# A change to a kernel

A Trainium2 kernel in Tile. Each change is traced through the code before it is run; then its result is given, and at the end why.

## The inputs

From the reference program:

~~~python
D_MODEL = 1024
BATCH = 1
SEQ = 1024
DEPTH = 1
DEC_BATCH = 8
DEC_SEQ = 16
PAST_LEN = 1024
CHUNK = 64
Q_BLOCK = 128
HG_HEADS = 4
HG_DK = 128
HG_DV = 128
MLA_HEADS = 4
MLA_NOPE = 128
MLA_ROPE = 64
MLA_V = 128
Q_LORA = 384
KV_LORA = 256
ROPE_THETA = 10000.0
MLA_SCALE = (MLA_NOPE + MLA_ROPE) ** -0.5
MIX_WIDTH = HG_HEADS * HG_DV + MLA_HEADS * MLA_V
IN_WIDTH = 2 * HG_HEADS * HG_DK + 2 * HG_HEADS * HG_DV + Q_LORA + KV_LORA + MLA_ROPE
D_FF = 2816
CONV_W = 3
EPS = 1e-6
kernel_name = 'hymba_hgrn2_mla_convglu_adaln_stream_step'
_drawn_inputs = setup_inputs
def setup_inputs(seed: int = 0) -> dict:
    key = jax.random.key(seed)
    ks = jax.random.split(key, 26)
    D = D_MODEL
    L = DEPTH
    def nrm(k, shape, scale):
        return jax.random.normal(k, shape, jnp.float32) * scale
    return {
        'x_prompt': nrm(ks[0], (BATCH, SEQ, D), 1.0),
        'x_sample': nrm(ks[1], (DEC_BATCH, DEC_SEQ, D), 1.0),
        'c_prompt': nrm(ks[2], (BATCH, D), 1.0),
        'c_sample': nrm(ks[3], (DEC_BATCH, D), 1.0),
        'cache_kv_latent': nrm(ks[4], (L, DEC_BATCH, PAST_LEN, KV_LORA), 1.0),
        'cache_k_rope': nrm(ks[5], (L, DEC_BATCH, PAST_LEN, MLA_ROPE), 1.0),
        'state_hgrn': nrm(ks[6], (L, DEC_BATCH, HG_HEADS, HG_DK, HG_DV), 0.5),
        'state_ffn_conv': nrm(ks[7], (L, DEC_BATCH, CONV_W - 1, D_FF), 1.0),
        'w_ada': nrm(ks[8], (L, D, 6 * D), 0.5 * D ** -0.5),
        'b_ada': nrm(ks[9], (L, 6 * D), 0.01),
        'norm_mix_gain': 1.0 + nrm(ks[10], (L, D), 0.02),
        'w_in': nrm(ks[11], (L, D, IN_WIDTH), D ** -0.5),
        'hg_lb_logits': nrm(ks[12], (L + 1, HG_HEADS * HG_DK), 0.1),
        'hg_norm_gain': 1.0 + nrm(ks[13], (L, HG_DV), 0.02),
        'mla_q_norm_gain': 1.0 + nrm(ks[14], (L, Q_LORA), 0.02),
        'mla_kv_norm_gain': 1.0 + nrm(ks[15], (L, KV_LORA), 0.02),
        'w_uq': nrm(ks[16], (L, Q_LORA, MLA_HEADS * (MLA_NOPE + MLA_ROPE)), Q_LORA ** -0.5),
        'w_uk': nrm(ks[17], (L, KV_LORA, MLA_HEADS, MLA_NOPE), KV_LORA ** -0.5),
        'w_uv': nrm(ks[18], (L, KV_LORA, MLA_HEADS, MLA_V), KV_LORA ** -0.5),
        'w_out': nrm(ks[19], (L, MIX_WIDTH, D), MIX_WIDTH ** -0.5),
        'norm_ffn_gain': 1.0 + nrm(ks[20], (L, D), 0.02),
        'w_up': nrm(ks[21], (L, D, 2 * D_FF), D ** -0.5),
        'conv_w': nrm(ks[22], (L, CONV_W, D_FF), CONV_W ** -0.5),
        'conv_b': nrm(ks[23], (L, D_FF), 0.01),
        'w_down': nrm(ks[24], (L, D_FF, D), D_FF ** -0.5),
        'final_norm_gain': 1.0 + nrm(ks[25], (D,), 0.02),
    }
def setup_inputs(seed=0):
    import zlib
    import numpy as np
    out = dict(_drawn_inputs(seed))
    spreads = {}
    factors = {'cache_kv_latent': 5.074,
     'cache_k_rope': 8.0,
     'norm_mix_gain': 2.996,
     'hg_norm_gain': 8.0,
     'mla_q_norm_gain': 8.0,
     'mla_kv_norm_gain': 3.011,
     'w_uq': 2.827,
     'w_uk': 3.138,
     'norm_ffn_gain': 8.876,
     'conv_b': 37.322,
     'final_norm_gain': 7.757}
    for name, (base, spread) in spreads.items():
        noise = np.random.default_rng([zlib.crc32(name.encode()), seed]).standard_normal(out[name].shape)
        drawn = base * np.exp(spread * noise) if base else spread * noise
        out[name] = __import__('jax').numpy.asarray(drawn.astype(out[name].dtype))
    for name, factor in factors.items():
        out[name] = (out[name] * factor).astype(out[name].dtype)
    return out
~~~

## The kernel

This version passes the check below. Parts that the changes do not touch are left out, as marked.

~~~python
import math
from contextlib import ExitStack
from itertools import chain
import numpy as np
import concourse.bacc as bacc
import concourse.bass as bass
import concourse.tile as tile
from concourse import mybir
from concourse.bass_utils import run_bass_kernel_spmd
F32 = mybir.dt.float32
F32R = mybir.dt.float32r
U8 = mybir.dt.uint8
AF = mybir.ActivationFunctionType
ALU = mybir.AluOpType
AX = mybir.AxisListType
P = 128
DM = 1024
SEQ = 1024
NB = 8
DS = 16
NSMP = NB * DS
T = SEQ + NSMP
PAST = 1024
HH = 4
QL = 384
KVL = 256
ROPE = 64
DFF = 2816
NFF = DFF // P
EPS = 1e-6
SCALE = (128 + 64) ** -0.5
HSCALE = 128 ** -0.5
KT = DM // P
TG = 384
NTG = 3
NT = T // P
HALF = T // 4
EXT = 2 + SEQ + NB * (DS + 2)
CV = EXT - 2
NEG = -3.0e38
SH1, SC1, G1, SH2, SC2, G2 = range(6)
ADA_BLOCKS = (
    [((SC1, i), (SH1, i)) for i in range(8)]
    + [((G1, 2 * i), (G1, 2 * i + 1)) for i in range(4)]
    + [((SC2, i), (SH2, i)) for i in range(8)]
    + [((G2, 2 * i), (G2, 2 * i + 1)) for i in range(4)]
)
V_BADA = 0
V_GMIX = 48
V_GFFN = 56
V_GFIN = 64
V_QG = 72
V_KVG = 75
V_HGG = 77
V_LB = 78
V_CW = 86
V_CB = 152
NV = 174
FB11, FB22, FB21, FT1, FT2, FT3, FT4 = range(7)
LEVELS = (0, 1, 2, 4, 8, 16)
def _masks():
    m = np.zeros((P, len(LEVELS), 32), np.float32)
    s = np.arange(P) % 32
    t = np.arange(32)
    for i, h in enumerate(LEVELS):
        if h == 0:
            ok = s[:, None] == t[None, :]
        else:
            ok = (
                (s[:, None] // (2 * h) == t[None, :] // (2 * h))
                & ((s[:, None] // h) % 2 == 0)
                & ((t[None, :] // h) % 2 == 1)
            )
        m[:, i] = ok
    return m
def _rope_tables():
    half = ROPE // 2
    inv = (10000.0 ** (-np.arange(half) / half)).astype(np.float32)
    pos = np.concatenate([np.arange(SEQ), np.tile(PAST + np.arange(DS), NB)]).astype(np.float32)
    ang = (pos[None, :] * inv[:, None]).astype(np.float32)
    cos = np.cos(ang.astype(np.float64)).astype(np.float32)
    sin = np.sin(ang.astype(np.float64)).astype(np.float32)
    return np.tile(cos, (4, 1)), np.concatenate([-sin, sin, -sin, sin], 0)
# ... lines 84 to 98 left out
    def unit(a):
        return a.reshape(a.shape[0] // P, P, a.shape[1]).transpose(1, 0, 2)
    def cols(a, o, n=P):
        return unit(a[:, o:o + n])
# ... lines 103 to 128 left out
    def ch(a):
        return a.reshape(-1, P).T
# ... lines 131 to 146 left out
OUTS = {
# ... lines 148 to 172 left out
class Layer:
    def __init__(self, tc, I, O, ctx):
        self.tc, self.nc, self.I, self.O = tc, tc.nc, I, O
        e = ctx.enter_context
        self.cp = e(tc.tile_pool(name="cp", bufs=1))
        self.pp = e(tc.tile_pool(name="pp", bufs=1, space=bass.MemoryType.PSUM))
        self.dp = e(tc.tile_pool(name="dp", bufs=1, space=bass.MemoryType.DRAM))
        self.wp = e(tc.tile_pool(name="wp", bufs=1))
        self.up = e(tc.tile_pool(name="up", bufs=1))
        self.n = 0
        self.slabs = {}
        self.bg, self.slow = [], []
    def name(self, s):
        self.n += 1
        return f"{s}{self.n}"
    def u(self, shape=(P, T), dt=F32, s="u"):
        return self.up.tile(list(shape), dt, tag="u", bufs=24, name=self.name(s))
    def b(self, shape=(P, T), dt=F32, s="b"):
        return self.up.tile(list(shape), dt, tag="b", bufs=12, name=self.name(s))
    def s(self, shape, dt=F32):
        return self.up.tile(list(shape), dt, tag="s", bufs=6, name=self.name("s"))
    def t(self, n=1, k="t"):
        return self.up.tile([P, n], F32, tag="t", bufs=12, name=self.name(k))
    def ps(self, tag="mm"):
        return self.pp.tile([P, 512], F32, tag=tag, bufs=4, name=self.name(tag))
    def w(self, shape, dt=F32):
        return self.wp.tile(list(shape), dt, tag="w", bufs=7, name=self.name("w"))
    def slab(self, kind, i, dt):
        if (kind, i, dt) not in self.slabs:
            self.slabs.pop((kind, i, F32 if dt == F32R else F32R), None)
            n = self.name(kind)
            if kind == "W":
                t = self.wp.tile([P, DM], dt, tag="w", bufs=7, name=n)
            else:
                t = self.up.tile([P, T if kind == "U" else EXT], dt, tag=kind.lower(), bufs=24 if kind == "U" else 12, name=n)
            self.slabs[kind, i, dt] = t
        return self.slabs[kind, i, dt]
    def U(self, i, n=T):
        return self.slab("U", i, F32R)[:, :n]
    def B(self, i, n=T, dt=F32):
        return self.slab("B", i, dt)[:, :n]
    def W(self, i, dt=F32R, n=DM):
        return self.slab("W", i, dt)[:, :n]
    def const(self, shape, dt=F32):
        return self.cp.tile(list(shape), dt, name=self.name("c"))
    def step(self, n):
        for _ in range(n):
            self.advance(self.bg)
        for _ in range(2):
            self.advance(self.slow)
    def advance(self, gens):
        for g in list(gens):
            if next(g, self) is self:
                gens.remove(g)
    def drain(self, gens=None):
        while gens or (gens is None and self.bg):
            self.advance(gens or self.bg)
    def wload(self, src, shape, eng=None, new=None):
        nc = self.nc
        w = new or self.w
        raw, hi, lo = w(shape), w(shape, F32R), w(shape, F32R)
# ... lines 234 to 242 left out
        return hi, lo
    def split(self, hi, lo, raw):
        self.nc.scalar.copy(hi, raw)
        self.nc.vector.tensor_sub(lo, raw, hi.bitcast(F32))
    def mm3(self, out, w, x, start, stop):
        mm = self.nc.tensor.matmul
        mm(out, lhsT=w[0], rhs=x[0], start=start, stop=False)
        mm(out, lhsT=w[0], rhs=x[1], start=False, stop=False)
        mm(out, lhsT=w[1], rhs=x[0], start=False, stop=stop)
    def rstd(self, r, v, l):
        nc = self.nc
        nc.scalar.activation(l, v, AF.Ln)
        nc.scalar.activation(r, l, AF.Exp, scale=-0.5)
        nc.vector.tensor_mul(l, r, r)
        nc.vector.scalar_tensor_tensor(l, v, -0.5, l, op0=ALU.mult, op1=ALU.mult)
        nc.vector.scalar_tensor_tensor(r, l, 1.5, r, op0=ALU.add, op1=ALU.mult)
    def ms(self, v, sq, n, tag="bg"):
        nc = self.nc
        w = sq.shape[-1]
        for o in range(0, w, 512):
            m = min(512, w - o)
            p = self.ps(tag)
            nc.tensor.matmul(p[:, :m], lhsT=self.ones, rhs=sq[:, o:o + m], start=True, stop=True)
            nc.vector.tensor_scalar(v[:, o:o + m], p[:, :m], 1.0 / n, EPS, op0=ALU.mult, op1=ALU.add)
    def explog(self):
        self.tc.keep_in_program_order(self.nc.scalar.preload_act_table_set("natural_log_exp_and_others"))
    def constants(self):
        nc, I = self.nc, self.I
        self.vec = self.const([P, NV])
        cst = self.const([P, 2 * P + 24])
        self.ident, self.ones = cst[:, :P], cst[:, P:2 * P]
        self.sel, self.of4, self.of2 = cst[:, 2 * P:2 * P + 18], cst[:, 2 * P + 18:2 * P + 22], cst[:, 2 * P + 22:]
        self.msk = self.const([P, len(LEVELS), 32], U8)
        self.mod = self.const([P, 6, KT, 9])
# ... lines 277 to 284 left out
        self.xs = [self.b(s="x") for _ in range(KT)]
# ... lines 286 to 290 left out
    def prepare(self):
        nc, I = self.nc, self.I
# ... lines 293 to 300 left out
        V = self.vec
# ... lines 302 to 316 left out
    def masks(self):
        mf = self.s([P, len(LEVELS), 32])
        self.nc.sync.dma_start(mf, self.I["msk"])
        self.nc.vector.tensor_copy(self.msk, mf)
    def ada_load(self, b, new=None):
        w = [(new or self.u)([P, 4, 256], s="wa") for _ in range(2)]
        for i in range(2):
            self.nc.sync.dma_start(w[i], self.I["w_ada"][b, :, 4 * i:4 * i + 4])
        return w
    def ada_mm(self, part, sc, w, first, last):
        for half in range(2):
            for j in range(4):
                self.nc.tensor.matmul(
                    part[32 * j:32 * j + 32, :256], lhsT=sc[:, 4 * half + j], rhs=w[half][:, j],
                    start=first and half == 0, stop=last and half == 1, tile_position=(0, 32 * j),
                )
    def ada_out(self, part, bs):
        nc = self.nc
        n = len(bs)
# ... lines 336 to 338 left out
        res = self.ps("bg")
# ... lines 340 to 352 left out
    def ada(self, b, w):
        part = self.ps("bg")
        self.ada_mm(part, self.sc[0], w, True, True)
        yield from self.ada_out(part, (b,))
    def ada_rest(self):
        for b in range(8, 24, 2):
            part = None
            for i in range(2):
                w = self.ada_load(b + i, self.b)
                yield
                part = part or self.ps("bg")
                self.ada_mm(part, self.sc[i], w, i == 0, i == 1)
            yield from self.ada_out(part, (b, b + 1))
    def smod(self, m, i):
        return self.mod[:, m, i, 1:9].unsqueeze(2).to_broadcast([P, NB, DS])
    def modulate(self, t, kt, sc, sh, lo, hi):
        nc = self.nc
        n = min(hi, SEQ) - lo
        if n > 0:
            nc.scalar.activation(t[:, :n], t[:, :n], AF.Identity, bias=self.mod[:, sh, kt, 0:1], scale=self.mod[:, sc, kt, 0:1])
        if hi > SEQ:
            v = t[:, n:].rearrange("p (b t) -> p b t", t=DS)
            nc.vector.tensor_mul(v, v, self.smod(sc, kt))
            nc.vector.tensor_add(v, v, self.smod(sh, kt))
    def front(self):
        nc, I = self.nc, self.I
        cs = [slice(TG * g, TG * g + TG) for g in range(NTG)]
        xs = self.xs
        h = self.h = [(self.u(dt=F32R, s="hh"), self.u(dt=F32R, s="hl")) for _ in range(KT)]
        r = {}
        def load(g):
            for kt in range(KT):
                nc.sync.dma_start(xs[kt][:, cs[g]], I["x"][kt, :, cs[g]])
        def weight(src, shape, new):
            raw, hi, lo = [f(shape, t) for f, t in zip(new, (F32, F32R, F32R))]
            nc.sync.dma_start(raw, src)
            def convert(eng, between=None):
                nc.scalar.copy(hi, raw)
                if between:
                    between()
                eng.tensor_sub(lo, raw, hi.bitcast(F32))
            return (hi, lo), convert
        def stats(g):
            c = cs[g]
            p = self.ps("bg")
# ... lines 398 to 416 left out
        def prep(kt, g):
            lo, hi = TG * g, min(TG * g + TG, SEQ)
            x, sc, sh = xs[kt], self.mod[:, SC1, kt, 0:1], self.mod[:, SH1, kt, 0:1]
            c = slice(lo, hi)
            nc.vector.scalar_tensor_tensor(x[:, c], x[:, c], sc, r[g][:, :hi - lo], op0=ALU.mult, op1=ALU.mult)
            nc.scalar.activation(h[kt][0][:, c], x[:, c], AF.Identity, bias=sh)
            nc.vector.scalar_tensor_tensor(h[kt][1][:, c], x[:, c], sh, h[kt][0][:, c].bitcast(F32), op0=ALU.add, op1=ALU.subtract)
            if hi < TG * g + TG:
                c = slice(SEQ, T)
                nc.vector.tensor_mul(x[:, c], x[:, c], r[g][:, hi - lo:])
                self.modulate(x[:, c], kt, SC1, SH1, SEQ, T)
                self.split(h[kt][0][:, c], h[kt][1][:, c], x[:, c])
        w, u = self.w, self.u
        W, wa = [], []
        banks = []
        def mult_u(i, kt, g, bank=None):
            w, b = W[i][0], bank or banks[i]
            self.mm3(b[:, :TG], (w[0][:, kt], w[1][:, kt]), (h[kt][0][:, cs[g]], h[kt][1][:, cs[g]]), kt == 0, kt == KT - 1)
        def mult_v(kt, j, bank):
            c = slice(P * j, P * j + P)
            w = W[3 + kt // 4][0]
            self.mm3(bank[:, :256], (h[kt][0][:, c], h[kt][1][:, c]), (w[0][:, kt % 4], w[1][:, kt % 4]), kt == 0, kt == KT - 1)
        def unit_w(j):
            W.append(weight(I["w_in"][j], [P, KT, P], (w, w, w)))
        def half_w(i, new):
            W.append(weight(I["w_hi"][0, :, 4 * i:4 * i + 4], [P, 4, 256], new))
# ... lines 443 to 458 left out
            banks += [self.ps("mm") for _ in range(4)] + [self.ps("bg") for _ in range(2)]
# ... lines 460 to 471 left out
                def us():
                    for i in range(2 if kt < 1 else 3):
                        for k in range(0 if i == 2 and kt == 1 else kt, kt + 1):
                            mult_u(i, k, 0)
                def vs_(n):
                    for k in range(0 if n == 2 else n, n + 1):
                        for j in range(3):
                            mult_v(k, j, banks[3 + j])
# ... lines 480 to 496 left out
        def out_u(i, g, bank):
            if i == 2:
                nc.scalar.mul(outs[i][:, cs[g]], bank[:, :TG], HSCALE)
            else:
                nc.scalar.copy(outs[i][:, cs[g]], bank[:, :TG])
        def out_v(j, bank):
            for i in range(2):
                nc.scalar.copy(vs[i][:, j], bank[:, P * i:P * i + P])
# ... lines 505 to 509 left out
            b = [self.ps("mm") for _ in range(3)]
# ... lines 511 to 523 left out
                p = self.ps("mm")
# ... lines 525 to 528 left out
    def fill(self):
        while self.queue and len(self.ahead) < 2:
            self.ahead.append(self.wload(*self.queue.pop(0)))
    def next_weight(self):
        self.fill()
        w = self.ahead.pop(0)
        self.fill()
        return w
    def unit(self, j, scale=None, steps=4, new=None):
        nc = self.nc
        w = self.next_weight()
# ... lines 540 to 551 left out
        return o
    def vpair(self, pr, steps=3):
        nc = self.nc
        ws = [self.next_weight() for _ in range(2)]
# ... lines 556 to 568 left out
    def hgrn(self, hd, hf, hg, hq, v):
        nc, I = self.nc, self.I
# ... lines 571 to 585 left out
        A = self.s([P, NT, 32])
        AF_ = self.b([P, NT, P], s="AF")
        nc.gpsimd.memset(AF_, 0.0)
        for li, h in enumerate(LEVELS + (32,)):
# ... lines 590 to 592 left out
            else:
                X = self.b(s="X")
                def vw(a, i):
                    return a[:, :ns].rearrange("p (n two h) -> p n two h", two=2, h=h)[:, :, i]
# ... lines 597 to 612 left out
            pb = self.ps("bg")
# ... lines 614 to 635 left out
        X = self.b([P, 8, 2, 64], s="X")
        def half(a, i):
            return a[:, :SEQ].rearrange("p (j c t) -> p j c t", c=2, t=64)[:, :, i]
# ... lines 639 to 649 left out
        pb = self.ps("bg")
# ... lines 651 to 661 left out
            pb = self.ps("bg")
# ... lines 663 to 666 left out
        S = self.b([P, 8, P], s="S")
        for o in range(0, 8, 4):
            pb = self.ps("bg")
# ... lines 670 to 683 left out
        pu = [self.ps("bg") for _ in range(2)]
# ... lines 685 to 691 left out
        pb = self.ps("bg")
# ... lines 693 to 699 left out
        ot, sq = self.b(s="ot"), self.b(s="sq")
# ... lines 701 to 703 left out
            pb = self.ps("bg")
# ... lines 705 to 720 left out
            p = self.ps("bg")[:, :TG]
# ... lines 722 to 729 left out
    def phase_b(self):
        self.mix = [self.dp.tile([P, T], F32, name=self.name("mix")) for _ in range(8)]
# ... lines 732 to 749 left out
        acc, sq = self.b(s="acc"), self.b(s="sq")
# ... lines 751 to 778 left out
    def latent_q(self, cq):
        yield from self.normed(cq, V_QG, QL)
        for t in cq:
            hi, lo = self.u(dt=F32R, s="cqh"), self.u(dt=F32R, s="cql")
            self.split(hi, lo, t)
            self.cqs.append((hi, lo))
            yield
    def latent_kv(self, lat):
        nc = self.nc
        yield from self.normed(lat, V_KVG, KVL)
        for j, t in enumerate(lat):
            nc.scalar.dma_start(self.O["lat_o"][j], t)
            hi, lo = self.b([P, SEQ], F32R, s="lh"), self.b([P, SEQ], F32R, s="ll")
            self.split(hi, lo, t[:, :SEQ])
            nc.gpsimd.tensor_copy(self.lat_s[:, j], t[:, SEQ:])
            self.lats.append((hi, lo))
            yield
    def rope_k(self, kp):
        nc = self.nc
        yield from self.rope(kp, self.b)
        nc.scalar.dma_start(self.O["kpe_o"], kp[:ROPE])
        self.kph, self.kpl = self.b([P, SEQ], F32R, s="kh"), self.b([P, SEQ], F32R, s="kl")
        self.split(self.kph, self.kpl, kp[:, :SEQ])
        nc.scalar.copy(self.kp_s, kp[:, SEQ:])
        yield
# ... lines 804 to 821 left out
        nc, I, V = self.nc, self.I, self.vec
# ... lines 823 to 832 left out
        lat.append(self.unit(15, steps=2, new=self.b))
        lat.append(self.unit(16, steps=2, new=self.b))
# ... lines 835 to 842 left out
        order = (4, 0, 1, 2, 3, 5)
# ... lines 844 to 886 left out
    def keys(self, pr):
        nc = self.nc
        K = []
# ... lines 890 to 901 left out
        V = []
# ... lines 903 to 917 left out
        for p, _ in pieces:
# ... lines 919 to 936 left out
        nc, mm = self.nc, self.nc.tensor.matmul
# ... lines 938 to 966 left out
            pb = self.ps("bg")
# ... lines 968 to 981 left out
        po = self.ps("bg")
# ... lines 983 to 994 left out
    def sample_mla(self):
        nc, I, mm = self.nc, self.I, self.nc.tensor.matmul
# ... lines 997 to 1000 left out
            p = self.ps("bg")
# ... lines 1002 to 1006 left out
        p = self.ps("bg")
# ... lines 1008 to 1010 left out
        for pr in range(NB // 2):
# ... lines 1012 to 1041 left out
            pb = self.ps("bg")
# ... lines 1043 to 1046 left out
                ps.append(self.ps("bg"))
# ... lines 1048 to 1068 left out
            PT = self.u([P, NT, P], s="PT")
            for o in range(0, NT, 4):
                m = min(4, NT - o)
                pb = self.ps("bg")
# ... lines 1073 to 1077 left out
            po = self.ps("bg")
# ... lines 1079 to 1085 left out
            pb = self.ps("bg")
# ... lines 1087 to 1094 left out
        pb = self.ps("bg")
# ... lines 1096 to 1103 left out
    def phase_c(self):
# ... lines 1105 to 1107 left out
        for pr in range(2):
            K, V = self.keys(pr)
# ... lines 1110 to 1123 left out
        self.values(soft[0], soft[1], self.weights_t(soft[1], soft[2]), soft[3])
    def sumsq(self, acc, x, first, eng=None):
        nc = self.nc
        eng = eng or nc.gpsimd
        if first:
            nc.scalar.activation(acc, x, AF.Square)
        else:
            sq = self.s([P, TG])
            nc.scalar.activation(sq, x, AF.Square)
            eng.tensor_add(acc, acc, sq)
    def out_weights(self):
        nc = self.nc
        while self.queue and not self.ahead:
            i = self.n_out % 2
            self.n_out += 1
            raw, hi, lo = [a.rearrange("p (k n) -> p k n", n=P) for a in (self.W(5 + i, F32), self.W(2 * i), self.W(2 * i + 1))]
            nc.sync.dma_start(raw, self.I["w_out"][self.queue.pop(0)])
            with self.tc.high_priority():
                nc.scalar.copy(hi, raw)
                nc.vector.tensor_sub(lo[:, :7], raw[:, :7], hi[:, :7].bitcast(F32))
                nc.gpsimd.tensor_sub(lo[:, 7:], raw[:, 7:], hi[:, 7:].bitcast(F32))
            self.ahead.append((hi, lo))
    def mixed(self, hf, ms):
        nc = self.nc
        n = 2 * HALF
        for k in range(0, KT, 2):
            raw, hi, lo = self.u([P, 2, n], s="mr"), self.u([P, 2, n], F32R, s="mh"), self.u([P, 2, n], F32R, s="ml")
            for i in range(2):
                nc.sync.dma_start(raw[:, i], self.mix[k + i][:, n * hf:n * hf + n])
            self.split(hi, lo, raw)
            ms += [(hi[:, i], lo[:, i]) for i in range(2)]
            yield
    def x2_slab(self, hf, k):
        if hf == 1 and k > 1:
            if k not in self.x2_more:
                self.x2_more[k] = self.u([P, 2, 2 * HALF], s="x2")
            return self.x2_more[k]
        return self.B((4, 6)[hf] + k).rearrange("p (two n) -> p two n", two=2)
    def proj_out(self, hf, ms, steps):
        nc = self.nc
        n = 2 * HALF
        base = n * hf
        st = self.B((10, 8)[hf]).rearrange("p (two n) -> p two n", two=2)
        acc, sq = st[:, 0], st[:, 1]
        self.x2_more, kept = {}, self.kept
        order = ((0, 1, 2, 3, 4, 5, 6, 7), (6, 7, 0, 1, 2, 3, 4, 5))[hf]
        for i, d in enumerate(order):
            x2 = self.x2_slab(hf, d % 4)[:, d // 4]
            nc.sync.dma_start(x2, self.I["x"][d, :, base:base + n])
            if hf and i < 2:
                w = kept[i]
            else:
                w = self.ahead.pop(0)
            if i < KT - 1 if hf == 0 else i:
                self.out_weights()
            self.kept = self.kept[-1:] + [w]
            for c in (slice(0, HALF), slice(HALF, n)):
                p = self.ps()
                for k in range(KT):
                    self.mm3(p[:, :HALF], (w[0][:, k], w[1][:, k]), [a[:, c] for a in ms[k]], k == 0, k == KT - 1)
                self.residual(x2[:, c], p, d, base + c.start, G1)
                self.step(steps)
            nc.scalar.dma_start(self.x2d[d][:, base:base + n], x2)
            nc.scalar.activation(sq if i else acc, x2, AF.Square)
            if i:
                nc.vector.tensor_add(acc, acc, sq)
        return acc
    def form_slabs(self, hf):
        if hf == 0:
            s = [self.U(i) for i in range(14)]
        else:
            s = [self.U(i) for i in range(14, 20)] + [self.B(i, T, F32R) for i in range(4, 8)] + [self.U(i) for i in range(20, 24)]
        s = [a.rearrange("p (k n) -> p k n", n=HALF) for a in s]
        order = (FB11, FB21, FB22, FT1, FT2, FT4, FT3)
        return {f: (s[2 * i], s[2 * i + 1]) for i, f in enumerate(order)}
    def norm2(self, hf, acc, forms):
        nc = self.nc
        n = 2 * HALF
        base = n * hf
        rv = self.B((11, 3)[hf]).rearrange("p (two n) -> p two n", two=2)
        r, v = rv[:, 0], rv[:, 1]
        for i in range(2):
            c = slice(HALF * i, HALF * i + HALF)
            p = self.ps("bg")[:, :HALF]
            nc.tensor.matmul(p, lhsT=self.ones, rhs=acc[:, c], start=True, stop=True)
            nc.vector.tensor_scalar(v[:, c], p, 1.0 / DM, EPS, op0=ALU.mult, op1=ALU.add)
        yield
        self.rstd(r, v, acc if hf == 0 else self.B(2, n))
        yield
        xs = [self.x2_slab(hf, k) for k in range(4)]
        forms.update(self.form_slabs(hf))
        if hf == 0:
            bs = [self.B(i).rearrange("p (k n) -> p k n", n=HALF) for i in range(4)]
        else:
            bs = [self.B(2).rearrange("p (k n) -> p k n", n=HALF)] + [self.u([P, 4, HALF], s="nb") for _ in range(3)]
        b12, b11, b22, b21 = bs
        for k in (2, 3, 0, 1):
            x = xs[k]
            nc.vector.tensor_mul(x, x, r.unsqueeze(1).to_broadcast([P, 2, n]))
            for i, outs in enumerate(((b12, b11), (b22, b21))):
                d = k + 4 * i
                for c, o in enumerate(outs):
                    lo = base + HALF * c
                    m = max(0, min(HALF, SEQ - lo))
                    nc.scalar.activation(o[:, k, :m], x[:, i, HALF * c:HALF * c + m], AF.Identity, bias=self.mod[:, SH2, d, 0:1], scale=self.mod[:, SC2, d, 0:1])
                    if m < HALF:
                        y, z = [a.rearrange("p (b t) -> p b t", t=DS) for a in (x[:, i, HALF * c + m:HALF * c + HALF], o[:, k, m:])]
                        nc.gpsimd.tensor_mul(z, y, self.smod(SC2, d))
                        nc.gpsimd.tensor_add(z, z, self.smod(SH2, d))
            yield
        def split(f, x):
            self.split(*forms[f], x)
        split(FB11, b11)
        yield
        split(FB21, b21)
        yield
        nc.vector.tensor_sub(b11, b12, b11)
        split(FB22, b22)
        yield
        nc.vector.tensor_sub(b12, b22, b12)
        nc.vector.tensor_sub(b22, b22, b11)
        split(FT1, b11)
        yield
        split(FT2, b22)
        nc.vector.tensor_sub(b21, b21, b22)
        yield
        split(FT4, b21)
        yield
        split(FT3, b12)
        yield
    def residual(self, x2, p, d, lo, m):
        nc = self.nc
        n = x2.shape[-1]
        k = min(n, SEQ - lo)
        nc.vector.scalar_tensor_tensor(x2[:, :k], p[:, :k], self.mod[:, m, d, 0:1], x2[:, :k], op0=ALU.mult, op1=ALU.add)
        if k < n:
            t = self.tmp()
            nc.vector.tensor_mul(t.rearrange("p (b t) -> p b t", t=DS), p[:, k:n].rearrange("p (b t) -> p b t", t=DS), self.smod(m, d))
            (nc.gpsimd if m == G1 else nc.vector).tensor_add(x2[:, k:], x2[:, k:], t)
    def phase_d(self):
        self.x2d = [self.dp.tile([P, T], F32, name=self.name("x2d")) for _ in range(KT)]
        self.forms = {}, {}
        ms0, ms1 = [], []
        self.drain([self.mixed(0, ms0)])
        self.bg = [chain(*self.bg, self.mixed(1, ms1))]
        acc0 = self.proj_out(0, ms0, 2)
        self.drain()
        self.drain(self.slow) if self.slow else None
        self.bg.append(self.norm2(0, acc0, self.forms[0]))
        for _ in range(6):
            self.advance(self.bg)
        acc1 = self.proj_out(1, ms1, 1)
        self.drain()
        self.prep = self.prepare_up(0)
        self.pieces = [next(self.prep) for _ in range(7)]
        self.drain([self.norm2(1, acc1, self.forms[1])])
    def prepare_up(self, j):
        nc, I = self.nc, self.I
        a, v = [self.B(i, DM).rearrange("p (k n) -> p k n", n=P) for i in (10, 11)]
        nc.sync.dma_start(a, I["w_up"][j, 0])
        nc.sync.dma_start(v, I["w_up"][j, 1])
        yield
        def form(i, x):
            t = self.W(i).rearrange("p (two k n) -> p two k n", two=2, n=P)
            self.split(t[:, 0], t[:, 1], x)
            return t[:, 0], t[:, 1]
        hi, lo = [self.W(i).rearrange("p (k n) -> p k n", n=P) for i in (0, 1)]
        self.split(hi, lo, a)
        yield [(hi[:, :4], lo[:, :4]), (hi[:, 4:], lo[:, 4:])]
        s1 = self.slab("B", 9, F32)[:, T // 2:T // 2 + 512].rearrange("p (k n) -> p k n", n=P)
        nc.vector.tensor_add(s1, v[:, :4], v[:, 4:])
        nc.vector.tensor_sub(v[:, :4], a[:, :4], v[:, :4])
        nc.vector.tensor_sub(a[:, :4], s1, a[:, :4])
        yield form(2, a[:, :4])
        yield form(3, s1)
        yield form(4, v[:, :4])
        yield form(5, v[:, 4:])
        nc.vector.tensor_sub(a[:, 4:], a[:, 4:], a[:, :4])
        yield form(6, a[:, 4:])
    def tmp(self):
        return self.s([P, P])
    def ffn(self):
        nc = self.nc
        self.gd = [self.dp.tile([P, T], F32, name=self.name("gd")) for _ in range(NFF)]
        sin, sout = self.s([P, NFF, NB, 2]), self.s([P, NFF, 9, 2])
        nc.sync.dma_start(sin, self.I["st_c"])
        for j in range(NFF):
            self.up_pair(j, sin, sout)
        nc.scalar.dma_start(self.O["cv_o"], sout)
        self.down()
    def up_pair(self, j, sin, sout):
        nc, V = self.nc, self.vec
        e = self.slab("B", (1, 3)[j % 2], F32)
        c, v = self.slab("B", 2, F32), self.B(0 if j < NFF - 1 else 1)
        nc.gpsimd.memset(e[:, :2], 0.0)
        nc.gpsimd.tensor_copy(self.seqs(e, 2)[:, :, :2], sin[:, j])
        (_, (a11, a12), s2, s1, s3, a22, s4) = self.pieces
        nxt = self.prepare_up(j + 1) if j + 1 < NFF else iter(())
        self.pieces = [next(nxt, None)]
        X, Y, W = {}, {}, {}
        p1, u3 = [self.slab("B", i, F32)[:, :T // 2].rearrange("p (h n) -> p h n", h=2) for i in (8, 9)]
        u2 = self.slab("B", 8, F32)[:, T // 2:T].rearrange("p (h n) -> p h n", h=2)
        def mult(acc, w, f, h, start, stop):
            hi, lo = self.forms[h][f]
            out = acc[h][:, :HALF]
            for k in range(4):
                for i, (l, x) in enumerate(((w[0], hi), (w[0], lo), (w[1], hi))):
                    nc.tensor.matmul(out, lhsT=l[:, k], rhs=x[:, k], start=start and k == 0 and i == 0, stop=stop and k == 3 and i == 2, skip_group_check=True)
        def snap(t, h):
            nc.scalar.copy(t[:, h], X[h][:, :HALF])
        def put_a(s, acc, h, i):
            lo = 2 * HALF * h + HALF * i
            hi = min(lo + HALF, SEQ)
            nc.vector.tensor_add(e[:, 2 + lo:2 + hi], s[:, h, :hi - lo], acc[h][:, :hi - lo])
            if hi - lo < HALF:
                x, y = [q.rearrange("p (b t) -> p b t", t=DS) for q in (s[:, h, hi - lo:], acc[h][:, hi - lo:HALF])]
                nc.vector.tensor_add(self.seqs(e, 2)[:, :, 2:], x, y)
        def do_p1(h):
            X[h] = self.ps("mm")
            mult(X, a11, FB11, h, True, True)
            snap(p1, h)
        def do_p2(h):
            Y[h] = self.ps("bg")
            mult(Y, a12, FB21, h, True, True)
            put_a(p1, Y, h, 1)
        def do_p6(h):
            mult(X, s2, FT2, h, False, True)
            snap(u2, h)
        def do_p5(h):
            W[h] = self.ps("bg")
            mult(W, s1, FT1, h, True, True)
        def do_p7(h):
            mult(X, s3, FT3, h, False, True)
            snap(u3, h)
            o = 2 * HALF * h
            nc.vector.tensor_add(v[:, o:o + HALF], u3[:, h], W[h][:, :HALF])
        def do_p4(h):
            mult(X, a22, FT4, h, False, True)
            o = 2 * HALF * h + HALF
            nc.scalar.copy(v[:, o:o + HALF], X[h][:, :HALF])
        def do_p3(h):
            mult(W, s4, FB22, h, False, True)
            put_a(u2, W, h, 0)
        steps = (do_p1, do_p2, do_p6, do_p5, do_p7, do_p4, do_p3)
        def more():
            self.pieces.append(next(nxt, None))
        if j in (0, NFF - 1):
            for h in range(2):
                for f in steps:
                    f(h)
            for _ in range(5):
                more()
        else:
            for i, f in enumerate(steps):
                for h in range(2):
                    f(h)
                if i >= 2:
                    more()
        nc.gpsimd.tensor_copy(sout[:, j, :NB], e[:, SEQ:SEQ + 18 * 8].rearrange("p (n c) -> p n c", c=18)[:, :, :2])
        nc.gpsimd.tensor_copy(sout[:, j, NB], e[:, EXT - 2:])
        w = [V[:, V_CW + NFF * i + j:V_CW + NFF * i + j + 1] for i in range(3)]
        nc.scalar.activation(c[:, :CV], e[:, :CV], AF.Identity, bias=V[:, V_CB + j:V_CB + j + 1], scale=w[0])
        for i in (1, 2):
            nc.vector.scalar_tensor_tensor(c[:, :CV], e[:, i:i + CV], w[i], c[:, :CV], op0=ALU.mult, op1=ALU.add)
        nc.scalar.activation(c[:, :CV], c[:, :CV], AF.Gelu)
        nc.vector.tensor_mul(v[:, :SEQ], v[:, :SEQ], c[:, :SEQ])
        vs = v[:, SEQ:].rearrange("p (b t) -> p b t", t=DS)
        nc.vector.tensor_mul(vs, vs, self.seqs(c, 2)[:, :, :DS])
        nc.scalar.dma_start(self.gd[j], v)
        more()
    def down(self):
        nc, I, V = self.nc, self.I, self.vec
        LAST = 2
        count = 0
        def two(a):
            return a[:, :896].rearrange("p (two n) -> p two n", two=2)
        wraw = [self.B(10, DM), self.B(11, DM)] + [self.W(i, F32) for i in range(4)]
        graw = [self.B(0, 896)] + [self.W(i, F32, 896) for i in (4, 5)]
# ... lines 1402 to 1423 left out
            pd = [self.ps("bg" if d < 4 else "mm") for d in range(KT - 1)]
            def mult(d, j, w, g):
                self.mm3(pd[d][:, :n], [a[:, P * d:P * d + P] for a in w], g, j == 0, j == NFF - 1)
# ... lines 1427 to 1434 left out
            pd.append(self.ps("mm"))
# ... lines 1436 to 1461 left out
        self.drain()
    def seqs(self, a, o):
        return a[:, SEQ + o:SEQ + o + NB * (DS + 2)].rearrange("p (b t) -> p b t", t=DS + 2)
    def pool_d(self, c):
        return (1, 2, 4) if c.start == 0 else () if c.stop == T else (1, 2, 3, 5, 6, 7)
    def final(self, c, x2, parts, v, r):
        nc = self.nc
        last = c.start == 0
# ... lines 1470 to 1487 left out
def body(tc, I, O):
    with ExitStack() as ctx:
        L = Layer(tc, I, O, ctx)
        L.constants()
        L.phase_b()
        L.phase_c()
        L.phase_d()
        L.ffn()
def kernel(**inputs):
    arrays = layout(inputs)
    nc = bacc.Bacc("TRN2", target_bir_lowering=False, num_devices=1)
    I = {k: nc.dram_tensor(f"in_{k}", a.shape, mybir.dt.from_np(a.dtype), kind="ExternalInput").ap() for k, a in arrays.items()}
    O = {k: nc.dram_tensor(f"out_{k}", list(s), F32, kind="ExternalOutput").ap() for k, s in OUTS.items()}
    with tile.TileContext(nc) as tc:
        body(tc, I, O)
    r = run_bass_kernel_spmd(nc, [{f"in_{k}": a for k, a in arrays.items()}], core_ids=[0])
    return unlayout({k: r.results[0][f"out_{k}"] for k in OUTS})
~~~

## The check

Each version is built for the chip and then run in the instruction-level simulator with its race detector on. The run must end, and the outputs must be finite and agree with the reference within bounds. A version can fail by a data race, a semaphore race, a deadlock, NaN or inf, wrong values, a read of memory that it has not written, or a refusal by the build. The simulator fills memory that was never written with NaN and refuses most reads of bytes that still belong to an earlier tile. Tile gives a tile its slot at its first write; tiles of one tag take their slots in the order in which the code first writes them, while other ready work may be reordered; a deadlock over slots is found when the kernel is built.

## Change 1, to the kernel above

~~~diff
--- before.py
+++ after.py
@@ -1,5 +1,5 @@
 import math
-from contextlib import ExitStack
+from contextlib import ExitStack, nullcontext
 from itertools import chain
 import numpy as np
 import concourse.bacc as bacc
@@ -56,7 +56,7 @@
 V_CW = 86
 V_CB = 152
 NV = 174
-FB11, FB22, FB21, FT1, FT2, FT3, FT4 = range(7)
+FB11, FB22, FB21, FT1, FT2, FT3, FT4, FB12 = range(8)
 LEVELS = (0, 1, 2, 4, 8, 16)
 def _masks():
     m = np.zeros((P, len(LEVELS), 32), np.float32)
@@ -1155,6 +1155,8 @@
             yield
     def x2_slab(self, hf, k):
         if hf == 1 and k > 1:
+            if k == 3:
+                return self.B(4).rearrange("p (two n) -> p two n", two=2)
             if k not in self.x2_more:
                 self.x2_more[k] = self.u([P, 2, 2 * HALF], s="x2")
             return self.x2_more[k]
@@ -1166,6 +1168,7 @@
         st = self.B((10, 8)[hf]).rearrange("p (two n) -> p two n", two=2)
         acc, sq = st[:, 0], st[:, 1]
         self.x2_more, kept = {}, self.kept
+        v = self.B(3, 2 * n)[:, n:] if hf else None
         order = ((0, 1, 2, 3, 4, 5, 6, 7), (6, 7, 0, 1, 2, 3, 4, 5))[hf]
         for i, d in enumerate(order):
             x2 = self.x2_slab(hf, d % 4)[:, d // 4]
@@ -1177,17 +1180,30 @@
             if i < KT - 1 if hf == 0 else i:
                 self.out_weights()
             self.kept = self.kept[-1:] + [w]
+            end = hf == 1 and i == KT - 1
             for c in (slice(0, HALF), slice(HALF, n)):
                 p = self.ps()
                 for k in range(KT):
                     self.mm3(p[:, :HALF], (w[0][:, k], w[1][:, k]), [a[:, c] for a in ms[k]], k == 0, k == KT - 1)
-                self.residual(x2[:, c], p, d, base + c.start, G1)
+                    if end and c.start and k == KT - 2:
+                        self.mean(acc, v, slice(0, HALF))
+                with self.tc.high_priority() if end else nullcontext():
+                    self.residual(x2[:, c], p, d, base + c.start, G1)
+                    if end:
+                        nc.scalar.activation(sq[:, c], x2[:, c], AF.Square)
+                        nc.vector.tensor_add(acc[:, c], acc[:, c], sq[:, c])
                 self.step(steps)
             nc.scalar.dma_start(self.x2d[d][:, base:base + n], x2)
-            nc.scalar.activation(sq if i else acc, x2, AF.Square)
-            if i:
-                nc.vector.tensor_add(acc, acc, sq)
-        return acc
+            if not end:
+                nc.scalar.activation(sq if i else acc, x2, AF.Square)
+                if i:
+                    nc.vector.tensor_add(acc, acc, sq)
+        return acc, sq
+    def mean(self, acc, v, c):
+        nc = self.nc
+        p = self.ps("bg")[:, :HALF]
+        nc.tensor.matmul(p, lhsT=self.ones, rhs=acc[:, c], start=True, stop=True)
+        nc.vector.tensor_scalar(v[:, c], p, 1.0 / DM, EPS, op0=ALU.mult, op1=ALU.add)
     def form_slabs(self, hf):
         if hf == 0:
             s = [self.U(i) for i in range(14)]
@@ -1196,61 +1212,80 @@
         s = [a.rearrange("p (k n) -> p k n", n=HALF) for a in s]
         order = (FB11, FB21, FB22, FT1, FT2, FT4, FT3)
         return {f: (s[2 * i], s[2 * i + 1]) for i, f in enumerate(order)}
-    def norm2(self, hf, acc, forms):
+    def norm2(self, acc, forms):
         nc = self.nc
         n = 2 * HALF
-        base = n * hf
-        rv = self.B((11, 3)[hf]).rearrange("p (two n) -> p two n", two=2)
+        rv = self.B(11).rearrange("p (two n) -> p two n", two=2)
         r, v = rv[:, 0], rv[:, 1]
         for i in range(2):
-            c = slice(HALF * i, HALF * i + HALF)
-            p = self.ps("bg")[:, :HALF]
-            nc.tensor.matmul(p, lhsT=self.ones, rhs=acc[:, c], start=True, stop=True)
-            nc.vector.tensor_scalar(v[:, c], p, 1.0 / DM, EPS, op0=ALU.mult, op1=ALU.add)
-        yield
-        self.rstd(r, v, acc if hf == 0 else self.B(2, n))
-        yield
-        xs = [self.x2_slab(hf, k) for k in range(4)]
-        forms.update(self.form_slabs(hf))
-        if hf == 0:
-            bs = [self.B(i).rearrange("p (k n) -> p k n", n=HALF) for i in range(4)]
-        else:
-            bs = [self.B(2).rearrange("p (k n) -> p k n", n=HALF)] + [self.u([P, 4, HALF], s="nb") for _ in range(3)]
+            self.mean(acc, v, slice(HALF * i, HALF * i + HALF))
+        yield
+        self.rstd(r, v, acc)
+        yield
+        forms.update(self.form_slabs(0))
+        bs = [self.B(i).rearrange("p (k n) -> p k n", n=HALF) for i in range(4)]
         b12, b11, b22, b21 = bs
-        for k in (2, 3, 0, 1):
-            x = xs[k]
+        for k in range(4):
+            x = self.x2_slab(0, k)
             nc.vector.tensor_mul(x, x, r.unsqueeze(1).to_broadcast([P, 2, n]))
             for i, outs in enumerate(((b12, b11), (b22, b21))):
-                d = k + 4 * i
                 for c, o in enumerate(outs):
-                    lo = base + HALF * c
-                    m = max(0, min(HALF, SEQ - lo))
-                    nc.scalar.activation(o[:, k, :m], x[:, i, HALF * c:HALF * c + m], AF.Identity, bias=self.mod[:, SH2, d, 0:1], scale=self.mod[:, SC2, d, 0:1])
-                    if m < HALF:
-                        y, z = [a.rearrange("p (b t) -> p b t", t=DS) for a in (x[:, i, HALF * c + m:HALF * c + HALF], o[:, k, m:])]
-                        nc.gpsimd.tensor_mul(z, y, self.smod(SC2, d))
-                        nc.gpsimd.tensor_add(z, z, self.smod(SH2, d))
+                    self.shifted(o[:, k], x[:, i, HALF * c:HALF * c + HALF], k + 4 * i)
             yield
-        def split(f, x):
-            self.split(*forms[f], x)
-        split(FB11, b11)
-        yield
-        split(FB21, b21)
-        yield
+        for f, b in ((FB11, b11), (FB21, b21), (FB22, b22)):
+            self.split(*forms[f], b)
+            yield
+        yield from self.sums(bs, forms)
+    def shifted(self, o, x, d):
+        self.nc.scalar.activation(o, x, AF.Identity, bias=self.mod[:, SH2, d, 0:1], scale=self.mod[:, SC2, d, 0:1])
+    def sums(self, bs, forms):
+        nc = self.nc
+        b12, b11, b22, b21 = bs
         nc.vector.tensor_sub(b11, b12, b11)
-        split(FB22, b22)
-        yield
         nc.vector.tensor_sub(b12, b22, b12)
         nc.vector.tensor_sub(b22, b22, b11)
-        split(FT1, b11)
-        yield
-        split(FT2, b22)
+        self.split(*forms[FT2], b22)
         nc.vector.tensor_sub(b21, b21, b22)
         yield
-        split(FT4, b21)
-        yield
-        split(FT3, b12)
-        yield
+        self.split(*forms[FT1], b11)
+        yield
+        self.split(*forms[FT4], b21)
+        yield
+        self.split(*forms[FT3], b12)
+        yield
+    def norm2_late(self, acc, sq, forms):
+        nc = self.nc
+        n = 2 * HALF
+        m = HALF - P
+        rv = self.B(3).rearrange("p (two n) -> p two n", two=2)
+        r, v = rv[:, 0], rv[:, 1]
+        xs = [self.x2_slab(1, k) for k in range(4)]
+        b12 = self.B(2).rearrange("p (k n) -> p k n", n=HALF)
+        b11, b22, b21 = [self.u([P, 4, HALF], s="nb") for _ in range(3)]
+        forms.update(self.form_slabs(1))
+        forms[FB12] = forms[FT1]
+        for c in range(2):
+            cs = slice(HALF * c, HALF * c + HALF)
+            if c:
+                self.mean(acc, v, cs)
+            self.rstd(r[:, cs], v[:, cs], sq[:, cs])
+            for k in (2, 3, 0, 1):
+                x = xs[k][:, :, cs]
+                nc.vector.tensor_mul(x, x, r[:, cs].unsqueeze(1).to_broadcast([P, 2, HALF]))
+                for i, o in enumerate((b12, b22) if c else (b11, b21)):
+                    if c:
+                        nc.gpsimd.tensor_copy(o[:, k, m:], x[:, i, m:])
+                        self.shifted(o[:, k, :m], x[:, i, :m], k + 4 * i)
+                    else:
+                        self.shifted(o[:, k], x[:, i], k + 4 * i)
+            for i, (f, o) in enumerate(((FB12, b12), (FB22, b22)) if c else ((FB11, b11), (FB21, b21))):
+                if c:
+                    z = o[:, :, m:].rearrange("p k (b t) -> p k b t", t=DS)
+                    for op, w in ((nc.vector.tensor_mul, SC2), (nc.vector.tensor_add, SH2)):
+                        op(z, z, self.mod[:, w, 4 * i:4 * i + 4, 1:].unsqueeze(3).to_broadcast([P, 4, NB, DS]))
+                self.split(*forms[f], o)
+            yield
+        yield from self.sums((b12, b11, b22, b21), forms)
     def residual(self, x2, p, d, lo, m):
         nc = self.nc
         n = x2.shape[-1]
@@ -1266,17 +1301,18 @@
         ms0, ms1 = [], []
         self.drain([self.mixed(0, ms0)])
         self.bg = [chain(*self.bg, self.mixed(1, ms1))]
-        acc0 = self.proj_out(0, ms0, 2)
+        acc0, _ = self.proj_out(0, ms0, 2)
         self.drain()
         self.drain(self.slow) if self.slow else None
-        self.bg.append(self.norm2(0, acc0, self.forms[0]))
+        self.bg.append(self.norm2(acc0, self.forms[0]))
         for _ in range(6):
             self.advance(self.bg)
-        acc1 = self.proj_out(1, ms1, 1)
+        acc1, sq1 = self.proj_out(1, ms1, 1)
         self.drain()
         self.prep = self.prepare_up(0)
         self.pieces = [next(self.prep) for _ in range(7)]
-        self.drain([self.norm2(1, acc1, self.forms[1])])
+        self.late = self.norm2_late(acc1, sq1, self.forms[1])
+        next(self.late)
     def prepare_up(self, j):
         nc, I = self.nc, self.I
         a, v = [self.B(i, DM).rearrange("p (k n) -> p k n", n=P) for i in (10, 11)]
@@ -1290,6 +1326,11 @@
         hi, lo = [self.W(i).rearrange("p (k n) -> p k n", n=P) for i in (0, 1)]
         self.split(hi, lo, a)
         yield [(hi[:, :4], lo[:, :4]), (hi[:, 4:], lo[:, 4:])]
+        if j == 0:
+            t = [self.s([P, 3, P], F32R) for _ in range(3)]
+            self.split(t[0], t[1], v[:, :3])
+            self.split(t[2][:, 0], t[2][:, 1], v[:, 3])
+            self.v0 = [[t[i][:, k] for k in range(3)] + [t[2][:, i]] for i in range(2)]
         s1 = self.slab("B", 9, F32)[:, T // 2:T // 2 + 512].rearrange("p (k n) -> p k n", n=P)
         nc.vector.tensor_add(s1, v[:, :4], v[:, 4:])
         nc.vector.tensor_sub(v[:, :4], a[:, :4], v[:, :4])
@@ -1331,8 +1372,10 @@
                     nc.tensor.matmul(out, lhsT=l[:, k], rhs=x[:, k], start=start and k == 0 and i == 0, stop=stop and k == 3 and i == 2, skip_group_check=True)
         def snap(t, h):
             nc.scalar.copy(t[:, h], X[h][:, :HALF])
+        def at(h, i):
+            return 2 * HALF * h + HALF * (i if h == 0 else 1 - i)
         def put_a(s, acc, h, i):
-            lo = 2 * HALF * h + HALF * i
+            lo = at(h, i)
             hi = min(lo + HALF, SEQ)
             nc.vector.tensor_add(e[:, 2 + lo:2 + hi], s[:, h, :hi - lo], acc[h][:, :hi - lo])
             if hi - lo < HALF:
@@ -1355,11 +1398,11 @@
         def do_p7(h):
             mult(X, s3, FT3, h, False, True)
             snap(u3, h)
-            o = 2 * HALF * h
+            o = at(h, 0)
             nc.vector.tensor_add(v[:, o:o + HALF], u3[:, h], W[h][:, :HALF])
         def do_p4(h):
             mult(X, a22, FT4, h, False, True)
-            o = 2 * HALF * h + HALF
+            o = at(h, 1)
             nc.scalar.copy(v[:, o:o + HALF], X[h][:, :HALF])
         def do_p3(h):
             mult(W, s4, FB22, h, False, True)
@@ -1367,12 +1410,40 @@
         steps = (do_p1, do_p2, do_p6, do_p5, do_p7, do_p4, do_p3)
         def more():
             self.pieces.append(next(nxt, None))
-        if j in (0, NFF - 1):
+        def plain(i, f1, f2, tag, order):
+            g, u = self.ps(tag), self.ps(tag)
+            ws = [[[[a[:, k] for k in range(4)] for a in m] for m in (a11, a12)], [self.v0, [[a[:, k] for k in range(4)] for a in a22]]]
+            seq = [(k, q, b) for k in order for q in range(2) for b in range(2)] if i else [(k, q, b) for q in range(2) for k in order for b in range(2)]
+            for k, q, b in seq:
+                hi, lo = self.forms[1][(f1, f2)[b]]
+                w = ws[q][b]
+                self.mm3((g, u)[q][:, :HALF], (w[0][k], w[1][k]), (hi[:, k], lo[:, k]), k == order[0] and b == 0, k == order[-1] and b == 1)
+            lo = at(1, i)
+            hi = min(lo + HALF, SEQ)
+            nc.scalar.copy(e[:, 2 + lo:2 + hi], g[:, :hi - lo])
+            if hi - lo < HALF:
+                nc.scalar.copy(self.seqs(e, 2)[:, :, 2:], g[:, hi - lo:HALF].rearrange("p (b t) -> p b t", t=DS))
+            nc.scalar.copy(v[:, lo:lo + HALF], u[:, :HALF])
+        if j == 0:
+            for i, f in enumerate(steps):
+                f(0)
+                if i == 1:
+                    next(self.late)
+            plain(1, FB11, FB21, "mm", (2, 3, 0, 1))
+            plain(0, FB12, FB22, "bg", (2, 3, 0, 1))
+            more()
+            next(self.late)
+            next(self.late)
+            more()
+            more()
+            for _ in self.late:
+                pass
+            for _ in range(2):
+                more()
+        elif j == NFF - 1:
             for h in range(2):
                 for f in steps:
                     f(h)
-            for _ in range(5):
-                more()
         else:
             for i, f in enumerate(steps):
                 for h in range(2):
~~~

### Trace

1. Hunks in order.
 - Import of `nullcontext`; new index `FB12`.
 - `x2_slab(1, 3)` becomes `B(4)` instead of a "u" tile.
 - `proj_out` gets `v` in `B(3)`, a per-half tail on the last `d`, a call of `mean` ("bg" bank) and a second return value.
 - `norm2` handles half 0 only, with `shifted` and `sums` split off; `norm2_late` is new for half 1.
 - `phase_d` runs one step of `self.late`.
 - `prepare_up(0)` adds three "s" tiles, `self.v0`.
 - `up_pair` gets `at` and `plain`, with a new `j == 0` branch.

2. Numbers: T = 1152, HALF = 288, n = 576. Half 1 covers columns 576..1151, cut at 864. Prompt ends at 1024, so its second quarter has 160 prompt columns, and `m = HALF - P` = 160. Half 0 ends at 576, so dropping the sample branch from `norm2` loses nothing.

3. Does `B(4)` as x2 of half 1 clash with half 0? `norm2` reads `x2_slab(0, 0)` = `B(4)`. `for _ in range(6): self.advance(self.bg)` runs the yields after mean, rstd and k = 0..3, so every half-0 x read is emitted before `proj_out(1)` writes d = 7 into `B(4)`. It is the same tile, so Tile orders the accesses. k = 0, 1 remain in `B(6)`, `B(7)`.

4. `form_slabs(1)` makes F32R tiles for `B(4)`..`B(7)`. Are the x handles lost? `xs = [self.x2_slab(1, k) for k in range(4)]` precedes it and holds the old tiles. Among the twelve "b" slots, the first new write is the FB12 split into the new `B(4)`, `B(5)`, after the c = 1 loop's last x reads. Old `B(5)` was last read by `norm2`; old `B(4)`, `B(6)`, `B(7)` end with that loop. No release depends on a later first write, so no cycle forms here.

5. `v = self.B(3, 2 * n)[:, n:]` is columns 576..1151, the same as `rv[:, 1]` later. `B(3)` is also `norm2`'s b21. Seven yields remain after the six advances; `step(1)` runs after each of 16 column halves, so b21's last use is emitted by about the eighth. `mean` comes in the sixteenth half. It is ordered on that tile.

6. The tail: for i = 7, c = 0 squares into `sq[:, :288]` and adds to `acc[:, :288]`; the mean matmul follows the k = 6 products of c = 1. The open group sits in an "mm" bank and mean in a "bg" bank, so its start flag clears bits only in its own bank, as the Trainium skill's PSUM page gives the zero region. c = 1 then completes `acc[:, 288:]`. The whole-width square is skipped by `if not end`, so nothing is counted twice.

7. Does up_pair 0 destroy `acc` before the second mean? `acc` is `B(8)` 0..575 and `sq` 576..1151. `p1[:, 0]` is 0..287 and `u2[:, 0]` is 576..863. The branch runs `f(0)` only, so `acc[:, 288:576]` and `sq[:, 288:576]` stay intact. `next(self.late)` comes after i = 1, by when only `p1[:, 0]` of `B(8)` has been written. `B(9)` is not used by late. b12 is `B(2)`, also `c`, but `c` is written only after late is exhausted. `e` is `B(1)` and `v` is `B(0)`, both left by `norm2`; r in `B(3)` is done before `e` uses it at j = 1.

8. "u" slots. `forms[0]` holds 14, x2 k = 2 holds 1, nb tiles 3, U14..U19 six: 24. FT2 goes to `B(6)`, `B(7)`. FT4's U20, U21 need two slots: x2 ends with the c = 1 loop and b22 with `tensor_sub(b21, b21, b22)`, which precedes the FT4 split. FT3's U22, U23 take those of b11 (last read in the FT1 split) and b21 (last read in the FT4 split). Before that, the eight ms1 tiles end with `proj_out(1)`'s matmuls. The order closes.

9. Does FB12 sharing FT1's slabs corrupt anything? `plain(0, FB12, FB22, ...)` is emitted before the third and fourth late steps. The third writes FT2; the fourth does `self.split(*forms[FT1], b11)`, waiting for plain's reads. From j = 1 on FT1 is right and FB12 is unused. The generator count is: phase_d c = 0; i = 1 gives c = 1; FT2; FT1; the loop finishes FT4 and FT3.

10. Columns. Late puts c = 0 into b11/b21 and c = 1 into b12/b22, reversed from half 0. `at(1, 1)` = 576 and `at(1, 0)` = 864 follow that in `put_a`, `do_p7` and `do_p4`. `plain(1, FB11, FB21)` fills e and v for 576..863; `plain(0)` fills 864..1023 plus 128 sample columns through `seqs`. All of v is written.

11. `plain` weights: g takes a11, a12; u takes v0 (A21, taken before `v[:, :4]` is overwritten by the subtraction) and a22. `self.v0` is a hi list and a lo list of four each, k = 3 from `t[2]`. Start is at k = 2, b = 0, stop at k = 1, b = 1, per bank; g and u are separate banks, so interleaving does not clear a neighbour. Banks: "mm" X, g, u; "bg" Y, W, mean, g, u rotate over 4, and Y and mean are evacuated by emitted instructions that need none of the later tiles.

12. "s" slots: three v0 tiles plus sin and sout make five of six; up_pair uses no `tmp`. Size 384 floats is below sout's 396, so the slot does not grow. In `prepare_up(1)`, the `W(0)`, `W(1)` rewrite comes at the first `more()`, after both plains. The piece count is 1 + 1 + 2 + 2 + final 1 = 7, as the unpacking wants. At j = 21 the dropped calls only appended None.

13. Sample modulation: `z` is [128, 4, 8, 16] and mod `[:, w, 4i:4i+4, 1:]` broadcasts to the same shape, with three free dims. The scalar-operand page names tensor_tensor's layout as three 3-D patterns, and the SBUF page takes partitions apart from the element steps, so three free dims fit. Index d = k + 4i matches. GpSimd's copy fills the sample columns and ACT `[:m]`, so the split reads no unwritten byte. All are SBUF fp32.

14. `sums` keeps the old algebra: T1 = b12−b11, T3 = b22−b12, T2 = b22−T1, T4 = b21−T2; FB22 is split before b22 changes in both callers. Left-out lines of `down`, `final` and `constants` are not judged.

15. Nothing found fails. The riskiest access is the second mean's read of `acc[:, 288:]` in `B(8)` inside up_pair 0, closed by `f(0)` confining writes to h = 0; next is FT1 over FB12, closed by program order. The forecast is a pass, with leftover doubt on slot ordering and the 3-dim broadcast.

Verdict before the run: it passes the check (chance of passing: 85 in 100).

### Result

The version passed the check.

## Why change 1 passed

A near version deadlocked:

~~~text
DeadlockException: Deadlock detected!
Tile W1342_13039 (needed by I-13066, InstDMACopy from kernel.py::1480) is waiting for a slot of tag 'w' of pool 'wp' (bufs=7); all of that tag's slots are held by W1022_6802, W1023_6803, W1164_8129, W1165_8132, W1166_8136, W987_6697, W988_6698.
Tile B1348_13045 (needed by I-13579, InstDMACopy from kernel.py::1516) is waiting for a slot of tag 'b' of pool 'up' (bufs=12); all of that tag's slots are held by B1019_6798, B1112_7540, B1129_7566, B1130_7567, B1131_7568, B1132_7569, B1133_7590, B1163_8121, B1176_8148, B1177_8149, B1178_8150, B1179_8151.
[cut]
~~~

From that version to this one:

~~~diff
--- before.py
+++ after.py
@@ -1246,11 +1246,11 @@
         nc.vector.tensor_sub(b22, b22, b11)
         self.split(*forms[FT2], b22)
+        nc.vector.tensor_sub(b21, b21, b22)
         yield
         self.split(*forms[FT1], b11)
         yield
+        self.split(*forms[FT4], b21)
+        yield
         self.split(*forms[FT3], b12)
-        nc.vector.tensor_sub(b21, b21, b22)
-        yield
-        self.split(*forms[FT4], b21)
         yield
     def norm2_late(self, acc, sq, forms):
~~~

The tightest place is tag "u" at the end of `norm2_late`. Its 24 slots hold 14 slabs of `forms[0]`, six of `forms[1]` (U14 to U19), the one x2 tile for k = 2 and three "nb" tiles (b11, b22, b21). FT4 and FT3 need four more tiles, and only those last four can give way. `nc.vector.tensor_sub(b21, b21, b22)` right after the FT2 split ends b22. After the FT1 split has ended b11, three slots can be free. FT4 takes two while b21 is still being read. Its split ends b21, so FT3 gets the third slot and b21's.

In the near version FT3 came first and took two of the slots of x2, b11 and b22. FT4's hi then took the third. Its lo needed b21's slot, yet `nc.vector.tensor_sub(lo, raw, hi.bitcast(F32))` reads b21 as it writes lo, so the slot could never be released.

The printed message names only DMA writes waiting on tags 'w' and 'b', and it is cut. Those are likely waits behind the "u" cycle. The deciding rule is Tile's, given with the check: a slot is taken at first write, in code order within a tag. The slot counts come from the code.

The trace in hindsight. Step 8 decided it. It counted 24 slots, gave FT4 the slots ended by x2 and b22, and gave FT3 those of b11 and b21. That is the order the near version broke. The pass settles, for the build and simulator, the slot-order doubt and the three-free-dim broadcast of step 13; the chip was not run. Step 13 partly leaned on inference, since the page cited names a layout of three 3-D patterns without speaking of this broadcast. Step 14 left `down`, `final` and `constants` unjudged, as their deciding lines are not printed.

To carry over. When a change reorders splits whose outputs first take slots of a full tag, count the slots free at each first write, and check that no output must take the slot of the very tile its own instruction reads.
